# A change to a kernel

A Trainium2 kernel in Tile. Each change is traced through the code before it is run; then its result is given, and at the end why.

## The inputs

From the reference program:

~~~python
D_MODEL = 2048
BATCH = 1
SEQ = 256
DEPTH = 2
CHUNK = 64
N_MIXERS = 3
EPS = 1e-6
DA_HEAD_DIM = 128
DA_HEADS = D_MODEL // (2 * DA_HEAD_DIM)
DA_VALUE_DIM = 2 * DA_HEAD_DIM
Q_BLOCK = 128
S5_GROUP = 16
S5_GROUPS = D_MODEL // S5_GROUP
S5_STATE = 64
S5_DT_MIN = 0.001
S5_DT_MAX = 0.1
RET_QK_DIM = 256
RET_HEADS = D_MODEL // RET_QK_DIM
RET_V_DIM = 2 * RET_QK_DIM
ROPE_BASE = 10000.0
D_FF = 4 * D_MODEL
N_A = (DEPTH + N_MIXERS - 1) // N_MIXERS
N_B = (DEPTH + N_MIXERS - 2) // N_MIXERS
N_C = DEPTH // N_MIXERS
F32 = jnp.float32
DEPTH_2 = 1
FOX_HEAD_DIM = 128
FOX_WIDTH = D_MODEL // 2
FOX_HEADS = FOX_WIDTH // FOX_HEAD_DIM
RWKV_HEAD_DIM = 64
RWKV_WIDTH = D_MODEL // 2
RWKV_HEADS = RWKV_WIDTH // RWKV_HEAD_DIM
DECAY_LORA = max(32, int(round(D_MODEL ** 0.5 * 1.8 / 32)) * 32)
AAA_LORA = max(32, int(round(D_MODEL ** 0.5 * 1.8 / 32)) * 32)
RMS_EPS = 1e-6
GN_EPS = 64e-5
L2_EPS = 1e-12
FOX_COLS = sum(FOX_SIZES)
RWKV_COLS = sum(RWKV_SIZES)
def setup_inputs(seed=0):
    out = dict(first_inputs(seed))
    for name, value in second_inputs(seed + 1).items():
        if name != "x":
            out[name + "_2"] = value
    return out
def setup_inputs(seed=0):
    import zlib
    import numpy as np
    out = dict(_drawn_inputs(seed))
    spreads = {}
    factors = {'a_subln': 3.411,
     'b_a_re': 64.0,
     'b_a_im': 30.12,
     'b_log_dt': 36.576,
     'b_b_re': 41.192,
     'b_b_im': 44.288,
     'b_c_re': 42.984,
     'b_c_im': 45.912,
     'fox_forget_bias_2': 21.92,
     'rwkv_w2_2': 4.965,
     'rwkv_a0_2': 5.784,
     'rwkv_r_k_2': 3.746,
     'rwkv_ln_w_2': 4.389,
     'rwkv_ln_b_2': 8.0}
    for name, (base, spread) in spreads.items():
        noise = np.random.default_rng([zlib.crc32(name.encode()), seed]).standard_normal(out[name].shape)
        drawn = base * np.exp(spread * noise) if base else spread * noise
        out[name] = __import__('jax').numpy.asarray(drawn.astype(out[name].dtype))
    for name, factor in factors.items():
        out[name] = (out[name] * factor).astype(out[name].dtype)
    return out
~~~

## The kernel

This version passes the check below. Parts that the changes do not touch are left out, as marked.

~~~python
import math
from contextlib import ExitStack
import numpy as np
import concourse.bass as bass
import concourse.tile as tile
from concourse import bacc as _bacc
from concourse import mybir
from concourse.bass_utils import run_bass_kernel_spmd
F32 = mybir.dt.float32
F32R = mybir.dt.float32r
I32 = mybir.dt.int32
AF = mybir.ActivationFunctionType
ALU = mybir.AluOpType
AX = mybir.AxisListType
PSUM = bass.MemoryType.PSUM
P = 128
D = 2048
T = 256
KC = D // P
NEG = -1.0e30
class Core:
    def __init__(self, ctx, tc, I):
        self.tc, self.nc, self.I = tc, tc.nc, I
        nc = tc.nc
        pool = lambda name, bufs, **k: ctx.enter_context(tc.tile_pool(reuse_waits="tile", name=name, bufs=bufs, **k))
        self.const = pool("const", 1)
        self.raw = pool("raw", 3)
        self.wh = pool("wh", 4)
        self.wl = pool("wl", 4)
        self.hp = pool("hp", 1)
        self.sm = pool("sm", 3)
        self.acc = pool("acc", 4, space=PSUM)
        self.ps = pool("ps", 4, space=PSUM)
# ... lines 34 to 40 stand in the diff
            while self.fill:
                try:
                    next(self.fill[0])
# ... lines 44 to 49 stand in the diff
                pass
        self.credit = 0.0
    def unit(self, ap):
        nc = self.nc
        w = self.raw.tile(list(ap.shape), F32, name="wraw")
        nc.sync.dma_start(w, ap)
        nk = ap.shape[1] // 2
        out = []
        for i in range(2):
# ... lines 59 to 61 left out
            self.split(h, l, src)
            out.append((h, l))
        return out
    def split(self, h, l, src):
        self.nc.scalar.copy(h, src)
        self.nc.vector.tensor_tensor(l, src, h.bitcast(F32), op=ALU.subtract)
    def bank(self, name="acc"):
        return self.acc.tile([P, 512], F32, name=name)
    def pst(self, name="ps"):
        return self.ps.tile([P, 512], F32, name=name)
    def dense_a(self, act, wap, kgs, evac, banks=None, first=True, last=True, kc0=0):
        nc = self.nc
        ah, al = act
        t = banks or [self.bank(), self.bank()]
        kgs = list(kgs)
        for kg in kgs:
            u = self.unit(wap(kg))
            for k4 in range(4):
                h, l = u[k4 // 2]
                k = kg * 4 + k4 - kc0
                k2 = k4 % 2
                st = first and kg == kgs[0] and k4 == 0
                en = last and kg == kgs[-1] and k4 == 3
                for tb in range(2):
                    sl = slice(tb * P, (tb + 1) * P)
                    nc.tensor.matmul(t[tb], lhsT=ah[:, k, sl], rhs=h[:, k2], start=st, stop=False)
                    nc.tensor.matmul(t[tb], lhsT=ah[:, k, sl], rhs=l[:, k2], start=False, stop=False)
                    nc.tensor.matmul(t[tb], lhsT=al[:, k, sl], rhs=h[:, k2], start=False, stop=en)
            self.tick()
        if evac:
            for tb in range(2):
                evac(tb, t[tb])
        return t
    def dense_b(self, act, wap, nkg, widths, evac):
        nc = self.nc
        ah, al = act
        nb = (len(widths) + 1) // 2
        t = [self.bank() for _ in range(nb)]
        for kg in range(nkg):
# ... lines 101 to 103 left out
            for kk in range(nk):
# ... lines 105 to 108 left out
                for m, w in enumerate(widths):
                    o = t[m // 2][:w, (m % 2) * T:(m % 2) * T + T]
                    cs = slice(c, c + w)
# ... lines 112 to 120 left out
    def rsqrt(self, v, w):
        nc = self.nc
        y = self.sm.tile([P, w], F32, name="rs_y")
        q = self.sm.tile([P, w], F32, name="rs_q")
# ... lines 125 to 132 left out
    def rstd(self, ss, n, eps, w):
        v = self.sm.tile([P, w], F32, name="rs_v")
        self.nc.vector.tensor_scalar(v, ss, 1.0 / n, eps, op0=ALU.mult, op1=ALU.add)
        return self.rsqrt(v, w)
    def load_gain(self, ap):
        g = self.raw.tile([P, D], F32, name="wraw")
        self.nc.sync.dma_start(g, ap.partition_broadcast(P))
        return g
# ... lines 141 to 182 stand in the diff
        def up(g):
            ah = ap.tile([P, 8, T], F32R, name="aT_h")
            al = ap.tile([P, 8, T], F32R, name="aT_l")
            for pn in range(2):
                def evac(banks, pn=pn):
                    for b in range(2):
                        r = tp.tile([P, 512], F32, name="m_r")
                        nc.scalar.activation(r, banks[b], AF.Relu)
                        nc.vector.tensor_tensor(r, r, r, op=ALU.mult)
                        ks = slice(pn * 4 + b * 2, pn * 4 + b * 2 + 2)
# ... lines 193 to 214 stand in the diff
        sp = c.enter_context(tc.tile_pool(reuse_waits="tile", name="da_s", bufs=2))
        lp = cp.tile([P, 4, P], F32, name="lp")
        nc.sync.dma_start(lp, I["a_lambda"].partition_broadcast(P))
        mask = cp.tile([P, 384], F32, name="da_mask")
        nc.sync.dma_start(mask, I["da_mask"])
        sub = cp.tile([P, 2], F32, name="subln")
        nc.sync.dma_start(sub, I["a_subln"])
        nc.vector.tensor_scalar(sub, sub, 0.8, None, op0=ALU.mult)
        l2 = cp.tile([P, 2], F32, name="l2")
        for i in range(2):
            j = cp.tile([P, P], F32, name="lj")
            nc.vector.tensor_tensor(j, lp[:, 2 * i], lp[:, 2 * i + 1], op=ALU.mult)
            nc.vector.tensor_reduce(l2[:, i:i + 1], j, axis=AX.X, op=ALU.add)
        nc.scalar.activation(l2, l2, AF.Exp)
        nlam = cp.tile([P, 1], F32, name="nlam")
        nc.vector.tensor_tensor(nlam, l2[:, 1:2], l2[:, 0:1], op=ALU.subtract)
        nc.vector.tensor_scalar(nlam, nlam, -(0.8 - 0.6 * math.exp(0.0)), None, op0=ALU.add)
        oh = cp.tile([P, KC, T], F32R, name="oT_h")
# ... lines 233 to 247 stand in the diff
                head = hp * 2 + hh
                ng = sp.tile([P, 4], F32, name="da_ng")
                sm = sp.tile([P, 4], F32, name="da_sm")
                pr = []
                for t in range(2):
                    m = hh * 2 + t
                    s = k.pst()
                    nc.tensor.matmul(s[:, 0:128], lhsT=q[:, m, 0:128], rhs=kk[:, m, 0:128], start=True, stop=True, skip_group_check=True)
                    nc.tensor.matmul(s[:, 128:384], lhsT=q[:, m, 128:256], rhs=kk[:, m], start=False, stop=True, skip_group_check=True)
                    ss = sp.tile([P, 384], F32, name="da_ss%d" % t)
                    for qb, sl in ((0, slice(0, 128)), (1, slice(128, 384))):
# ... lines 259 to 269 stand in the diff
                for qb, sl in ((0, slice(0, 128)), (1, slice(128, 384))):
                    nc.vector.tensor_scalar(pr[0][:, sl], pr[0][:, sl], sm[:, qb:qb + 1], None, op0=ALU.mult)
                    nc.vector.scalar_tensor_tensor(pd[:, sl], pr[1][:, sl], sm[:, 2 + qb:3 + qb], pr[0][:, sl], op0=ALU.mult, op1=ALU.add)
                tp = k.pst()
                for i in range(3):
                    nc.tensor.transpose(tp[:, i * P:(i + 1) * P], pd[:, i * P:(i + 1) * P], k.ident)
                pT = sp.tile([P, 384], F32, name="da_pT")
                nc.scalar.copy(pT, tp[:, :384])
                o = k.pst()
                vs = slice(hh * 256, hh * 256 + 256)
                nc.tensor.matmul(o[:, 0:256], lhsT=pT[:, 0:128], rhs=v[:, 0, vs], start=True, stop=True, skip_group_check=True)
                nc.tensor.matmul(o[:, 256:512], lhsT=pT[:, 128:256], rhs=v[:, 0, vs], start=False, stop=False, skip_group_check=True)
                nc.tensor.matmul(o[:, 256:512], lhsT=pT[:, 256:384], rhs=v[:, 1, vs], start=False, stop=True, skip_group_check=True)
                s2 = sp.tile([P, 2], F32, name="da_s2")
                junk = sp.tile([P, 256], F32, name="da_j")
                for qb in range(2):
                    nc.scalar.activation(junk, o[:, qb * 256:qb * 256 + 256], AF.Square, accum_out=s2[:, qb:qb + 1])
                r = k.rstd(s2, 256, 1e-6, 2)
                y = sp.tile([P, 2, 256], F32, name="da_y")
                for qb in range(2):
                    nc.scalar.activation(y[:, qb], o[:, qb * 256:qb * 256 + 256], AF.Copy, scale=r[:, qb:qb + 1])
                tp = k.pst()
                for vc in range(2):
                    for qb in range(2):
                        nc.tensor.transpose(tp[:, vc * 256 + qb * P:vc * 256 + qb * P + P], y[:, qb, vc * P:(vc + 1) * P], k.ident)
                for vc in range(2):
                    kc = head * 2 + vc
# ... lines 297 to 305 stand in the diff
class S5:
    def __init__(self, k, dram, gain):
        self.k, self.gain = k, gain
        self.E = dram.tile([NB, P, 16, P], F32, name="s5_E")
        self.F = dram.tile([NB, P, 8, 2, P], F32, name="s5_F")
        self.T = dram.tile([NB, P, 16, P], F32, name="s5_T")
        self.A8 = dram.tile([P, 4, 64], F32, name="s5_A8")
# ... lines 313 to 378 left out
    def tables(self):
        with ExitStack() as c:
            pool = lambda n: c.enter_context(self.k.tc.tile_pool(reuse_waits="tile", name=n, bufs=1, side="right"))
            self.cp, self.wp = pool("s5_c"), pool("s5_w")
            yield from self.table_steps()
    def table_steps(self):
        k, I = self.k, self.k.I
# ... lines 386 to 388 left out
        def tmp():
            cnt[0] += 1
            return self.cp.tile([P, 64], F32, name="s5_t%d" % (cnt[0] % 16))
        def keep(n, w=64):
            return self.cp.tile([P, w], F32, name="s5_" + n)
# ... lines 394 to 396 left out
        for gp in range(2):
# ... lines 398 to 472 left out
        for b in range(NB):
# ... lines 474 to 502 left out
            for gp in range(2):
                hs = slice(gp * 64, gp * 64 + 64)
                v.tensor_copy(bd[hs, :, :, gp], e[hs, :, :, 7].rearrange("p r a c -> p a r c"))
            kt = k.pst()
            for gq in range(2):
                for qd in range(4):
                    pr = gq * 4 + qd
                    for ri in range(2):
                        nc.tensor.matmul(kt[qd * 32:qd * 32 + 32, gq * P:gq * P + P], lhsT=bd[:, pr, ri].rearrange("p g c -> p (g c)"),
                                         rhs=g[:, ri, pr, 0:8].rearrange("p t c -> p (t c)"), start=gq == 0 and ri == 0, stop=ri == 1, skip_group_check=True)
            yield
            nc.scalar.copy(ks[:, :, 1], kt[:, :256].rearrange("p (a n) -> p a n", a=2))
            for gq in range(2):
                v.scalar_tensor_tensor(ks[:, gq, 1, 0:16], dm, dp[:, b * 2 + gq:b * 2 + gq + 1], ks[:, gq, 1, 0:16], op0=ALU.mult, op1=ALU.add)
            yield
            kf = ks.rearrange("p a z n -> p a (z n)")
            for i in range(SG):
                nc.sync.dma_start(self.T[b, i * 16:i * 16 + 16].rearrange("c (a q) n -> q c a n", a=2), kf[:, :, P - 16 * i:2 * P - 16 * i])
                if i % 2:
# ... lines 522 to 527 stand in the diff
        self.et = []
        self.xc = ExitStack()
        xp = lambda n: self.xc.enter_context(k.tc.tile_pool(reuse_waits="tile", name=n, bufs=1, side="right"))
        kp = xp("sm_k")
        ld = lambda n, shape, src: (lambda t: (k.nc.sync.dma_start(t, src), t)[1])(kp.tile(shape, F32, name="sx_" + n))
        self.gt = kp.tile([P, 512], F32, name="sx_gain")
        for qd in range(4):
            k.nc.sync.dma_start(self.gt[qd * 32:qd * 32 + 32], self.gain[qd * 512:qd * 512 + 512].partition_broadcast(32))
# ... lines 536 to 553 stand in the diff
        with ExitStack() as c:
            pool = lambda c, n, b: c.enter_context(tc.tile_pool(reuse_waits="tile", name=n, bufs=b))
            cp = pool(c, "sm_c", 1)
            A8 = cp.tile([P, 2, 2, 64], F32, name="sx_A8")
            nc.sync.dma_start(A8.rearrange("p a b n -> p (a b) n"), self.A8)
            U = cp.tile([P, 32, P], F32, name="sx_U")
            S = cp.tile([P, 2, 64, NCH + 1], F32, name="sx_S")
            v.memset(S[:, :, :, 0:1], 0.0)
            c2 = ExitStack()
            hp = pool(c2, "sm_h", 1)
            ep = pool(c2, "sm_e", 2)
            r = k.row_rstd()
            rb = k.pst()
            for tb in range(2):
                rd = cp.tile([P, SG], F32, name="sx_rd%d" % tb)
                v.tensor_scalar(rd, self.ds, r[:, tb:tb + 1], None, op0=ALU.mult)
                nc.tensor.matmul(rb[:, 0:SG], lhsT=self.sel[:, tb], rhs=rd, start=tb == 0, stop=tb == 1)
            r8 = cp.tile([P, SG], F32, name="sx_r8")
            v.tensor_copy(r8, rb[:, 0:SG])
            hg = hp.tile([P, 32, SG, 16], F32, name="sx_hg")
            def normed(lo, hi):
                cs = slice(lo * 16, hi * 16)
                sp = lambda z: z.rearrange("p (g c) -> p g c", c=16)
                for j in range(SG):
                    v.scalar_tensor_tensor(hg[:, lo:hi, j], sp(self.x8[:, j, cs]), r8[:, j:j + 1], sp(self.gt[:, cs]), op0=ALU.mult, op1=ALU.mult)
# ... lines 579 to 622 left out
            for i in range(10):
                if i == 1:
                    normed(8, 16)
                if i == 2:
                    normed(16, 32)
                    self.xc.close()
                    fp = self.rc.enter_context(tc.tile_pool(reuse_waits="tile", name="sm_f", bufs=1, side="right"))
                    fb = [fp.tile([P, 4, 2, 256], F32, name="sx_f%d" % n) for n in range(2)]
# ... lines 631 to 635 left out
                    in_u(i)
                if 0 < i < 9:
                    sums(i - 1)
                if i > 1:
                    to_s(i - 2)
                if i >= 5:
                    go(c0, 9)
            c2.close()
            gp_ = pool(c, "sm_g", 1)
            g8 = gp_.tile([P, SG, 512], F32, name="sx_g8")
            gh = k.hp.tile([P, KC, T], F32R, name="hT_h")
            gl_ = k.hp.tile([P, KC, T], F32R, name="hT_l")
            f = gp_.tile([P, 4, 2, 256], F32, name="sx_f2")
            nc.gpsimd.memset(f, 0.0)
            fb.append(f)
            load_f(2)
            def load_t(b):
# ... lines 653 to 655 left out
            def y_in(b, t, tt):
                for gl in range(4):
                    for qd in range(4):
                        nc.tensor.matmul(t[qd * 32:qd * 32 + 32, gl * P:gl * P + P], lhsT=U[:, b * 4 + gl, qd * 32:qd * 32 + 32],
                                         rhs=tt[:, (gl // 2 * 4 + qd) * 2 + gl % 2], start=gl == 0, stop=False, skip_group_check=True)
            def y_states(b, t):
                for gq in range(2):
                    for qd in range(4):
                        pr = gq * 4 + qd
# ... lines 665 to 683 left out
            val, gate = [k.bank(), k.bank()], [k.bank(), k.bank()]
# ... lines 685 to 688 left out
            t = k.pst()
            y_in(0, t, load_t(0))
            for b in range(8):
                y_states(b, t)
                if b < 7:
                    t = k.pst()
                    y_in(b + 1, t, load_t(b + 1))
                if b < 3:
                    go(c1, (20, 20, 3 * NCH)[b])
                if b % 2:
                    to_g(b // 2)
                elif b:
                    kg = b // 2 - 1
                    k.dense_a(act, w(0), [kg], None, banks=val, first=kg == 0, last=False)
# ... lines 703 to 715 stand in the diff
                else:
                    val = k.dense_a(act, w(nb), range(4), None)
                    k.dense_a(act, w(4 + nb), range(4), evac)
FB = dict(q=0, k=2, v=4, za=6, r=8, kr=10, vr=12, zb=14, ga=16, gb=20)
KAPPA = math.exp(-0.5)
class Hybrid:
    def __init__(self, k, ctx, dram):
        self.k, self.tc, self.nc, self.I = k, k.tc, k.nc, k.I
        self.dram = dram
        pool = lambda n, b: ctx.enter_context(k.tc.tile_pool(reuse_waits="tile", name=n, bufs=b))
        self.cp = pool("hy_c", 1)
        self.op = pool("hy_o", 1)
        nc, I, cp = self.nc, self.I, self.cp
        ld = lambda n, shape: (lambda t: (nc.sync.dma_start(t, I[n]), t)[1])(cp.tile(shape, F32, name="h_" + n))
        self.vec = ld("h_vec", [P, 11, 8])
        self.muw = ld("h_muw", [P, 2])
        self.fb = ld("h_fb", [P, 1])
        self.ones = ld("h_ones", [P, P])
        self.mask = ld("h_mask", [P, P])
        self.d0 = ld("h_d0", [P, 512])
        self.cm = ld("h_cm", [P, 384])
        self.ob = self.op.tile([P, 8, T], F32, name="obT")
        self.oa = self.op.tile([P, 8, T], F32, name="oaT")
        self.wd = cp.tile([96, T], F32, name="h_wd")
        self.ad = cp.tile([96, T], F32, name="h_ad")
        self.LA = cp.tile([P, 2, T], F32, name="h_LA")
        self.RA = cp.tile([P, 2, T], F32, name="h_RA")
        self.geps = cp.tile([P, 1], F32, name="h_geps")
        nc.vector.memset(self.geps, 64e-5)
    def blk(self, name, i):
        w = self.I["h_w_in"]
        return lambda kg: w[FB[name] + i, kg]
# ... lines 748 to 806 left out
    def quad(self, q, cols):
# ... lines 808 to 811 left out
        sl = slice(i0, i0 + 2)
        r, kr, vr = (c[:, sl] for c in cols)
        vec = lambda i, m: self.vec[:, i, 2 * q + m:2 * q + m + 1]
        W = lambda n: wp.tile([P, 2, T], F32, name="w_" + n)
# ... lines 816 to 818 left out
        sg, a = W("sg"), W("a")
# ... lines 820 to 827 left out
        kk, t1, t2 = W("kk"), W("t1"), W("t2")
        for m in range(2):
            v.tensor_scalar(kk[:, m], kr[:, m], vec(6, m), None, op0=ALU.mult)
        TT(t1, kk, kk, op=ALU.mult)
# ... lines 832 to 836 left out
        TT(kk, kk, t1, op=ALU.mult)
# ... lines 838 to 843 left out
        bs = k.pst()
        nc.tensor.matmul(bs, lhsT=self.ones, rhs=fl(t2), start=True, stop=True)
# ... lines 846 to 848 left out
        v.tensor_tensor_scan(fl(L), self.d0, fl(sg), 0.0, op0=ALU.mult, op1=ALU.add)
        TT(sg, L, sg, op=ALU.subtract)
        eP, eX, eN = W("eP"), sg, t1
        sc.activation(eP, L, AF.Exp, scale=-KAPPA)
        sc.activation(eX, sg, AF.Exp, scale=-KAPPA)
        sc.activation(eN, L, AF.Exp, scale=KAPPA)
# ... lines 855 to 857 left out
        TT(a, kk, a, op=ALU.mult)
# ... lines 859 to 867 left out
        TT(ch(eN, full), ch(eN, full), eC.broadcast_to([P, 2, 4, 64]), op=ALU.mult)
# ... lines 869 to 907 left out
        pr = mp.tile([32, 256], F32, name="r_pr")
# ... lines 909 to 928 left out
        for hh in range(2):
            a0, b0 = slice(hh * 64, hh * 64 + 32), slice(hh * 64 + 32, hh * 64 + 64)
            for m in range(2):
                for c in range(4):
                    o = (m * 4 + c) * 32
                    nc.tensor.matmul(t[b0, o:o + 32], lhsT=GB[a0, m, c, 0, 32:64], rhs=T11[a0, m * 4 + c], start=True, stop=True,
                                     skip_group_check=True, tile_position=(hh * 64, hh * 64 + 32))
# ... lines 936 to 940 left out
        for hh in range(2):
            a0, b0 = slice(hh * 64, hh * 64 + 32), slice(hh * 64 + 32, hh * 64 + 64)
            for m in range(2):
                for c in range(4):
                    o = (m * 4 + c) * 32
                    nc.tensor.matmul(t[a0, o:o + 32], lhsT=Ws[b0, o:o + 32], rhs=XT[b0, m, c, 32:64], start=True, stop=True,
                                     skip_group_check=True, tile_position=(hh * 64 + 32, hh * 64))
# ... lines 948 to 998 left out
        sc.activation(fl(t3), vb, AF.Sqrt, bias=self.geps, scale=1.0 / 64.0)
# ... lines 1000 to 1004 left out
    def fox_cols(self, hT, p):
        k, nc = self.k, self.nc
        out = {}
        for n in ("q", "k"):
            t = self.fp.tile([P, 4, T], F32, name="f_" + n)
            out[n] = t
            def evac(banks, t=t, n=n):
                for b in range(2):
                    nc.scalar.activation(t[:, 2 * b:2 * b + 2], banks[b].rearrange("p (m t) -> p m t", m=2), AF.Copy,
                                         scale=P ** -0.5 if n == "q" else 1.0)
# ... lines 1015 to 1019 left out
    def fox(self, p, f):
        k, nc = self.k, self.nc
        v, sc = nc.vector, nc.scalar
        sp = self.sp
        for j in range(4):
            h = p * 4 + j
            s = k.pst()
            q, kk = f["q"], f["k"]
# ... lines 1028 to 1030 left out
            bs = slice(32 * (h % 4), 32 * (h % 4) + 2)
# ... lines 1032 to 1036 left out
            ng = sp.tile([P, 2], F32, name="f_ng")
            sm = sp.tile([P, 2], F32, name="f_sm")
# ... lines 1039 to 1059 left out
    def run(self):
        k, nc, tc, I = self.k, self.nc, self.tc, self.I
        v = nc.vector
        hT = k.hT
        sd = [self.dram.tile([4, 2, P, 512], F32, name="h_s" + n) for n in "ab"]
        with ExitStack() as c:
            P_ = lambda n, b: c.enter_context(tc.tile_pool(reuse_waits="tile", name=n, bufs=b))
            gp = P_("hy_g", 2)
            with ExitStack() as c1:
                self.small(hT, c1.enter_context(tc.tile_pool(reuse_waits="tile", name="hy_u0", bufs=1)))
            with ExitStack() as c1:
                P1 = lambda n, b: c1.enter_context(tc.tile_pool(reuse_waits="tile", name=n, bufs=b))
# ... lines 1072 to 1098 left out
            for n, o, mi in (("za", self.oa, None), ("zb", self.ob, 3)):
                oh = op.tile([P, 8, T], F32R, name=n + "_h")
                ol = op.tile([P, 8, T], F32R, name=n + "_l")
                og.append((oh, ol))
                for pn in range(2):
# ... lines 1104 to 1115 left out
                    k.dense_b(hT, self.blk(n, pn), 4, [P] * 4, evac)
            mh = k.hp.tile([P, KC, T], F32R, name="hT_h")
            ml = k.hp.tile([P, KC, T], F32R, name="hT_l")
            for pn in range(4):
                ts = [None, None]
                for i, wn in ((0, "h_w_pf"), (1, "h_w_pr")):
                    def evac(banks, i=i, pn=pn):
                        for b in range(2):
# ... lines 1124 to 1126 left out
                            v.tensor_tensor(t, banks[b], g, op=ALU.mult)
                            if i == 0:
                                ts[b] = t
                            else:
                                o = slice(pn * 4 + 2 * b, pn * 4 + 2 * b + 2)
                                v.tensor_tensor(t, t, ts[b], op=ALU.add)
# ... lines 1133 to 1138 stand in the diff
    v = nc.vector
    with ExitStack() as ctx:
        k = Core(ctx, tc, I)
        dram = ctx.enter_context(tc.tile_pool(reuse_waits="tile", name="dram", bufs=1, space=bass.MemoryType.DRAM))
        xd = dram.tile([T, D], F32, name="x_keep")
        rows = lambda ap: ap.rearrange("(b p) d -> p b d", p=P)
        blk = lambda tb, nb: (slice(None), tb, slice(nb * 512, nb * 512 + 512))
        def xpool(c):
            k.x = c.enter_context(tc.tile_pool(reuse_waits="tile", name="xp", bufs=1)).tile([P, 2, D], F32, name="x_sb")
# ... lines 1148 to 1216 stand in the diff
            m = Hybrid(k, c, dram).run()
        with ExitStack() as c:
            xpool(c)
            nc.sync.dma_start(k.x, rows(xd))
            k.new_stats()
# ... lines 1222 to 1231 stand in the diff
            for nb in range(4):
                for tb in range(2):
                    o = k.x[blk(tb, nb)]
                    if tb:
                        nc.scalar.activation(o, o, AF.Copy, scale=r[:, tb:tb + 1])
                    else:
                        v.tensor_scalar(o, o, r[:, tb:tb + 1], None, op0=ALU.mult)
                    nc.sync.dma_start(rows(out)[blk(tb, nb)], o)
def retile(w):
    kk, n = w.shape
    return np.ascontiguousarray(w.reshape(kk // 512, 4, P, n // 512, 512).transpose(3, 0, 2, 1, 4))
def layout(a):
# ... lines 1244 to 1246 left out
    o["norm_mix"], o["norm_mlp"], o["norm_final"] = f["norm_mix"], f["norm_mlp"], f["norm_final"]
# ... lines 1248 to 1250 left out
    o["a_w_out"] = retile(f["a_w_out"][0])
    o["mlp_w1"] = np.stack([retile(f["mlp_w1"][i]) for i in range(2)])
    o["mlp_w2"] = np.stack([retile(f["mlp_w2"][i]) for i in range(2)])
# ... lines 1254 to 1309 left out
~~~

## The check

Each version is built for the chip and then run in the instruction-level simulator with its race detector on. The run must end, and the outputs must be finite and agree with the reference within bounds. A version can fail by a data race, a semaphore race, a deadlock, NaN or inf, wrong values, a read of memory that it has not written, or a refusal by the build. The simulator fills memory that was never written with NaN and refuses most reads of bytes that still belong to an earlier tile. Tile gives a tile its slot at its first write; tiles of one tag take their slots in the order in which the code first writes them, while other ready work may be reordered; a deadlock over slots is found when the kernel is built. The race detector takes semaphore waits and drains, with what follows from them, as order. Queue order serves between TensorE's matmuls and transposes, except in the row-tile case below; on another engine it does not order a compute instruction's write after an earlier compute instruction's read, whatever the distance. It also counts as data races, when nothing orders them, two engines on one PSUM bank and 32-partition quadrant, reads included; two matmuls from different row tiles of one tiling mode into one bank and quadrant; and two Pool instructions in which different Q7 cores both read or both write the same 16 partitions, the cores being counted from each operand's start partition. A wait on an engine's compute instruction covers its earlier compute instructions. Most reads of SBUF or PSUM bytes last written under another tensor's name are refused, padding included.

## Change 1, to the kernel above

~~~diff
--- before.py
+++ after.py
@@ -34,7 +34,11 @@
         self.ident = self.const.tile([P, P], F32, name="ident")
         nc.sync.dma_start(self.ident, I["ident"])
         self.fill, self.rate, self.credit = [], 1.0, 0.0
+        self.pend = []
+        self.ones = self.const.tile([P, P], F32, name="ones")
+        nc.vector.memset(self.ones, 1.0)
     def tick(self):
+        self.flush()
         self.credit += self.rate
         while self.credit >= 1.0:
             self.credit -= 1.0
@@ -44,6 +48,9 @@
                     break
                 except StopIteration:
                     self.fill.pop(0)
+    def flush(self):
+        while self.pend:
+            self.pend.pop(0)()
     def drain(self):
         while self.fill:
             for _ in self.fill.pop(0):
@@ -141,42 +148,59 @@
     def new_stats(self):
         self.ss = self.sm.tile([P, 2, 4], F32, name="n_ss")
     def stat(self, tb, nb):
-        j = self.yp.tile([P, 512], F32, name="n_y")
+        j = self.yp.tile([P, 512], F32, name="n_j", bufs=1)
         self.nc.scalar.activation(j, self.x[:, tb, nb * 512:(nb + 1) * 512], AF.Square, accum_out=self.ss[:, tb, nb:nb + 1])
     def row_rstd(self):
         s = self.sm.tile([P, 2], F32, name="n_s")
         self.nc.vector.tensor_reduce(s, self.ss, axis=AX.X, op=ALU.add)
         return self.rstd(s, D, 1e-6, 2)
-    def norm(self, gain):
-        r = self.row_rstd()
-        def normed(y, tb, cs):
-            self.nc.vector.scalar_tensor_tensor(y, self.x[:, tb, cs], r[:, tb:tb + 1], gain[:, cs], op0=ALU.mult, op1=ALU.mult)
-        return self.norm_with(normed)
-    def norm_with(self, normed):
-        nc = self.nc
-        h = self.hp.tile([P, KC, T], F32R, name="hT_h")
-        l = self.hp.tile([P, KC, T], F32R, name="hT_l")
-        for c in range(4):
-            cs = slice(c * 512, (c + 1) * 512)
-            for tb in range(2):
-                y = self.yp.tile([P, 512], F32, name="n_y")
-                normed(y, tb, cs)
-                t = self.pst()
-                for j in range(4):
-                    nc.tensor.transpose(t[:, j * P:(j + 1) * P], y[:, j * P:(j + 1) * P], self.ident)
-                o = (slice(None), slice(c * 4, c * 4 + 4), slice(tb * P, tb * P + P))
-                self.split(h[o], l[o], t.rearrange("p (k t) -> p k t", k=4))
-        return h, l
-    def add_x(self, tb, nb, bank, last=True, hook=None):
+    def gain_block(self, ap, nb, pool=None, name="n_g"):
+        g = (pool or self.yp).tile([P, 512], F32, name=name)
+        self.nc.sync.dma_start(g, ap[nb * 512:nb * 512 + 512].partition_broadcast(P))
+        return g
+    def start_norm(self, gain, pool=None):
+        pool = pool or self.hp
+        self.new_stats()
+        h = pool.tile([P, KC, T], F32R, name="hT_h")
+        l = pool.tile([P, KC, T], F32R, name="hT_l")
+        self.hT = h, l
+        g = [self.gain_block(gain, nb) for nb in range(2)]
+        def hook(tb, nb):
+            self.stat(tb, nb)
+            y = self.yp.tile([P, 512], F32, name="n_y", bufs=3)
+            self.nc.vector.tensor_tensor(y, self.x[:, tb, nb * 512:nb * 512 + 512], g[nb], op=ALU.mult)
+            if tb and nb < 2:
+                g.append(self.gain_block(gain, nb + 2))
+            self.pend.append(lambda: self.turn(y, tb, nb, lambda o, t: self.split(h[o], l[o], t)))
+            if tb and nb == 3:
+                self.pend.append(self.end_norm)
+        return hook
+    def turn(self, y, tb, nb, put):
+        t = self.pst()
+        for j in range(4):
+            self.nc.tensor.transpose(t[:, j * P:(j + 1) * P], y[:, j * P:(j + 1) * P], self.ident)
+        put((slice(None), slice(nb * 4, nb * 4 + 4), slice(tb * P, tb * P + P)), t.rearrange("p (k t) -> p k t", k=4))
+    def end_norm(self):
+        self.r = self.row_rstd()
+    def spread(self, r, out):
+        d = self.yp.tile([P, T], F32, name="n_d", bufs=1)
+        t = self.pst()
+        for tb in range(2):
+            sl = slice(tb * P, tb * P + P)
+            self.nc.vector.tensor_scalar(d[:, sl], self.ident, r[:, tb:tb + 1], None, op0=ALU.mult)
+            self.nc.tensor.matmul(t[:, sl], lhsT=self.ones, rhs=d[:, sl], start=tb == 0, stop=tb == 1, skip_group_check=True)
+        self.nc.scalar.copy(out, t[:, 0:T])
+    def add_x(self, tb, nb, bank, hook=None, scale=None):
         o = self.x[:, tb, nb * 512:(nb + 1) * 512]
-        self.nc.vector.tensor_tensor(o, o, bank, op=ALU.add)
-        if last:
-            self.stat(tb, nb)
-            if hook:
-                hook(tb, nb)
-def mlp(k, gain, w1, w2, before_last=None, hook=None):
+        if scale is None:
+            self.nc.vector.tensor_tensor(o, o, bank, op=ALU.add)
+        else:
+            self.nc.vector.scalar_tensor_tensor(o, bank, scale[:, tb:tb + 1], o, op0=ALU.mult, op1=ALU.add)
+        if hook:
+            hook(tb, nb)
+def mlp(k, w1, w2, last):
     nc, tc = k.nc, k.tc
-    hT = k.norm(k.load_gain(gain))
+    hT = k.hT
     with ExitStack() as c:
         ap = c.enter_context(tc.tile_pool(reuse_waits="tile", name="mlp_a", bufs=2))
         tp = c.enter_context(tc.tile_pool(reuse_waits="tile", name="mlp_t", bufs=3))
@@ -193,22 +217,21 @@
                         k.split(ah[:, ks], al[:, ks], r.rearrange("p (k t) -> p k t", k=2))
                 k.dense_b(hT, lambda kg: w1[g * 2 + pn, kg], 4, [P] * 4, evac)
             return ah, al
-        def down(g, a):
+        def down(g, a, hook=None):
             for nb in range(4):
-                k.dense_a(a, lambda kg: w2[nb, kg], [g * 2, g * 2 + 1], lambda tb, bk: k.add_x(tb, nb, bk, g == 7, hook), kc0=g * 8)
+                k.dense_a(a, lambda kg: w2[nb, kg], [g * 2, g * 2 + 1], lambda tb, bk: k.add_x(tb, nb, bk, hook, r2), kc0=g * 8)
         prev = up(0)
+        r2 = ap.tile([P, 2], F32, name="m_r2", bufs=1)
+        nc.vector.tensor_tensor(r2, k.r, k.r, op=ALU.mult)
         for g in range(1, 8):
             cur = up(g)
             down(g - 1, prev)
             prev = cur
-        if before_last:
-            before_last()
-        k.new_stats()
-        down(7, prev)
-def diff_attention(k):
+        down(7, prev, last())
+def diff_attention(k, last):
     nc, tc, I = k.nc, k.tc, k.I
     w = I["a_w_in"]
-    hT = k.norm(k.load_gain(I["norm_mix"][0]))
+    hT = k.hT
     with ExitStack() as c:
         cp = c.enter_context(tc.tile_pool(reuse_waits="tile", name="da_c", bufs=1))
         qp = c.enter_context(tc.tile_pool(reuse_waits="tile", name="da_q", bufs=2))
@@ -233,15 +256,24 @@
         ol = cp.tile([P, KC, T], F32R, name="oT_l")
         for hp in range(4):
             v = qp.tile([P, 2, 512], F32, name="da_v")
-            k.dense_a(hT, lambda kg: w[8 + hp, kg], range(4), lambda tb, bk: nc.scalar.copy(v[:, tb], bk))
+            k.dense_a(hT, lambda kg: w[8 + hp, kg], range(4), lambda tb, bk: nc.scalar.activation(v[:, tb], bk, AF.Copy, scale=k.r[:, tb:tb + 1]))
+            if hp == 0:
+                rb = cp.tile([P, T], F32, name="da_rb")
+                k.spread(k.r, rb)
+                rq = cp.tile([P, 4], F32, name="da_rq")
+                nrq = cp.tile([P, 4], F32, name="da_nrq")
+                nc.vector.tensor_scalar(rq[:, 0:2], k.r, P ** -0.5, None, op0=ALU.mult)
+                nc.vector.tensor_copy(rq[:, 2:4], rq[:, 0:2])
+                nc.vector.tensor_scalar(nrq, rq, -1.0, None, op0=ALU.mult)
             q = qp.tile([P, 4, T], F32, name="da_qT")
             kk = qp.tile([P, 4, T], F32, name="da_kT")
             def eq(banks):
                 for b in range(2):
-                    nc.scalar.activation(q[:, 2 * b:2 * b + 2], banks[b].rearrange("p (m t) -> p m t", m=2), AF.Copy, scale=P ** -0.5)
+                    nc.scalar.copy(q[:, 2 * b:2 * b + 2], banks[b].rearrange("p (m t) -> p m t", m=2))
             def ek(banks):
                 for b in range(2):
-                    nc.scalar.copy(kk[:, 2 * b:2 * b + 2], banks[b].rearrange("p (m t) -> p m t", m=2))
+                    nc.vector.tensor_tensor(kk[:, 2 * b:2 * b + 2], banks[b].rearrange("p (m t) -> p m t", m=2),
+                                            rb.unsqueeze(1).broadcast_to([P, 2, T]), op=ALU.mult)
             k.dense_b(hT, lambda kg: w[hp, kg], 4, [P] * 4, eq)
             k.dense_b(hT, lambda kg: w[4 + hp, kg], 4, [P] * 4, ek)
             for hh in range(2):
@@ -259,11 +291,11 @@
                         nc.vector.tensor_tensor_reduce(ss[:, sl], s[:, sl], mask[:, sl], 1.0, 3 * NEG, op0=ALU.add, op1=ALU.max,
                                                        accum_out=ng[:, 2 * t + qb:2 * t + qb + 1])
                     pr.append(ss)
-                nc.vector.tensor_scalar(ng, ng, -1.0, None, op0=ALU.mult)
+                nc.vector.tensor_tensor(ng, ng, nrq, op=ALU.mult)
                 for t in range(2):
                     for qb, sl in ((0, slice(0, 128)), (1, slice(128, 384))):
                         j = 2 * t + qb
-                        nc.scalar.activation(pr[t][:, sl], pr[t][:, sl], AF.Exp, bias=ng[:, j:j + 1], accum_out=sm[:, j:j + 1])
+                        nc.scalar.activation(pr[t][:, sl], pr[t][:, sl], AF.Exp, bias=ng[:, j:j + 1], scale=rq[:, j:j + 1], accum_out=sm[:, j:j + 1])
                 nc.vector.reciprocal(sm, sm)
                 nc.vector.tensor_scalar(sm[:, 2:4], sm[:, 2:4], nlam, None, op0=ALU.mult)
                 pd = sp.tile([P, 384], F32, name="da_pd")
@@ -297,9 +329,9 @@
                     sl = slice(vc * 256, vc * 256 + 256)
                     nc.scalar.activation(oh[:, kc], tp[:, sl], AF.Copy, scale=sub[:, vc:vc + 1])
                     nc.vector.scalar_tensor_tensor(ol[:, kc], tp[:, sl], sub[:, vc:vc + 1], oh[:, kc].bitcast(F32), op0=ALU.mult, op1=ALU.subtract)
-        k.new_stats()
+        hook = last()
         for nb in range(4):
-            k.dense_a((oh, ol), lambda kg: I["a_w_out"][nb, kg], range(4), lambda tb, bk: k.add_x(tb, nb, bk))
+            k.dense_a((oh, ol), lambda kg: I["a_w_out"][nb, kg], range(4), lambda tb, bk: k.add_x(tb, nb, bk, hook))
 SG = 8
 NCH = T // SG
 NB = 8
@@ -522,6 +554,8 @@
                     yield
     def before(self):
         k = self.k
+        k.drain()
+        k.new_stats()
         self.rc = ExitStack()
         rp = lambda n, b: self.rc.enter_context(k.tc.tile_pool(reuse_waits="tile", name=n, bufs=b, side="right"))
         self.ep = rp("sm_E", 3)
@@ -536,18 +570,20 @@
         self.sel = ld("sel", [P, 2, P], k.I["s5_sel"])
         self.ds = ld("ds", [P, SG], k.I["s5_dsel"])
         self.x8 = xp("sm_x").tile([P, SG, 512], F32, name="sx_x8")
+        return self.hook
     def load_e(self, b):
         t = self.ep.tile([P, 16, P], F32, name="sx_E")
         self.k.nc.sync.dma_start(t, self.E[b])
         return t
     def hook(self, tb, nb):
+        self.k.stat(tb, nb)
         for b in [nb] * (nb == 3) if tb else [nb - 1] * (nb > 0):
             for h in range(2):
                 o = b * 32 + h * 16
                 self.k.nc.sync.dma_start(self.x8[o:o + 16], self.k.x[:, h, b * 512:b * 512 + 512])
         if tb and nb < 3:
             self.et.append(self.load_e(nb))
-    def mixer(self):
+    def mixer(self, last):
         k, I = self.k, self.k.I
         nc, tc = k.nc, k.tc
         v = nc.vector
@@ -703,13 +739,13 @@
                     k.dense_a(act, w(4), [kg], None, banks=gate, first=kg == 0, last=False)
             self.rc.close()
             sp = pool(c, "sm_s", 2)
-            k.new_stats()
+            hook = last()
             for nb in range(4):
                 def evac(tb, bk):
                     sg = sp.tile([P, 512], F32, name="sx_sg")
                     nc.scalar.activation(sg, bk, AF.Sigmoid)
                     v.tensor_tensor(sg, val[tb], sg, op=ALU.mult)
-                    k.add_x(tb, nb, sg)
+                    k.add_x(tb, nb, sg, hook)
                 if nb == 0:
                     k.dense_a(act, w(0), [3], None, banks=val, first=False)
                     k.dense_a(act, w(4), [3], evac, banks=gate, first=False)
@@ -1133,6 +1169,52 @@
                                 k.split(mh[:, o], ml[:, o], t.rearrange("p (m t) -> p m t", m=2))
                     k.dense_b(og[i], lambda kg: I[wn][pn, kg], 2, [P] * 4, evac)
         return mh, ml
+class Final:
+    def __init__(self, k, I, ctx):
+        self.k, self.I, self.ctx = k, I, ctx
+    def before(self):
+        k, I = self.k, self.I
+        nc = k.nc
+        k.new_stats()
+        self.s2 = k.const.tile([P, 2, 4], F32, name="n_s2")
+        fp = self.fp = self.ctx.enter_context(k.tc.tile_pool(reuse_waits="tile", name="fin", bufs=1, side="right"))
+        self.z = fp.tile([P, KC, T], F32, name="n_z")
+        def hook(tb, nb):
+            o = k.x[:, tb, nb * 512:nb * 512 + 512]
+            k.stat(tb, nb)
+            if tb == 0:
+                self.g = [k.gain_block(I["norm_final"], nb, fp), k.gain_block(I["h_gain"], nb, fp, "n_g2")]
+            nc.vector.tensor_tensor(o, o, self.g[0], op=ALU.mult)
+            j = k.yp.tile([P, 512], F32, name="n_j", bufs=1)
+            nc.scalar.activation(j, o, AF.Square, accum_out=self.s2[:, tb, nb:nb + 1])
+            y = k.yp.tile([P, 512], F32, name="n_y", bufs=3)
+            nc.vector.tensor_tensor(y, o, self.g[1], op=ALU.mult)
+            k.pend.append(lambda: k.turn(y, tb, nb, lambda o, t: nc.scalar.copy(self.z[o], t)))
+        return hook
+    def run(self):
+        k = self.k
+        nc, v = k.nc, k.nc.vector
+        r = k.row_rstd()
+        q = k.sm.tile([P, 2], F32, name="f_q")
+        v.tensor_reduce(q, self.s2, axis=AX.X, op=ALU.add)
+        v.tensor_tensor(q, q, r, op=ALU.mult)
+        v.tensor_tensor(q, q, r, op=ALU.mult)
+        r2 = k.rstd(q, D, 1e-6, 2)
+        v.tensor_tensor(r2, r2, r, op=ALU.mult)
+        k.flush()
+        rb = self.fp.tile([P, T], F32, name="n_rb")
+        k.spread(r2, rb)
+        h = k.hp.tile([P, KC, T], F32R, name="hT_h")
+        l = k.hp.tile([P, KC, T], F32R, name="hT_l")
+        k.hT = h, l
+        for c in range(8):
+            o = slice(2 * c, 2 * c + 2)
+            v.tensor_tensor(self.z[:, o], self.z[:, o], rb.unsqueeze(1).broadcast_to([P, 2, T]), op=ALU.mult)
+            k.split(h[:, o], l[:, o], self.z[:, o])
+        for nb in range(4):
+            for tb in range(2):
+                o = k.x[:, tb, nb * 512:nb * 512 + 512]
+                nc.scalar.activation(o, o, AF.Copy, scale=r[:, tb:tb + 1])
 ALL = (1, 2, 3, 4, 5, 6, 7)
 def emit(tc, I, out, stages=ALL):
     nc = tc.nc
@@ -1148,69 +1230,49 @@
             k.yp = c.enter_context(tc.tile_pool(reuse_waits="tile", name="yp", bufs=2))
         def done():
             nc.sync.dma_start(rows(out), k.x)
+        first = stages[0]
         with ExitStack() as cx:
             xpool(cx)
-            k.new_stats()
-            for nb in range(4):
-                for tb in range(2):
-                    nc.sync.dma_start(k.x[blk(tb, nb)], rows(I["x"])[blk(tb, nb)])
-                    k.stat(tb, nb)
+            def stage(n, gain, pool=None):
+                return k.start_norm(gain, pool) if n in stages else k.new_stats() or k.stat
+            def load(hook, nbs):
+                bs = [(tb, nb) for nb in nbs for tb in range(2)]
+                for b in bs:
+                    nc.sync.dma_start(k.x[blk(*b)], rows(I["x"])[blk(*b)])
+                for b in bs:
+                    hook(*b)
+            last = {}
+            last[1] = lambda: stage(1, I["norm_mix"][0])
+            last[2] = lambda: stage(2, I["norm_mlp"][0])
+            s5 = S5(k, dram, I["norm_mix"][1])
+            last[3] = s5.before if 3 in stages else lambda: stage(3, None)
+            def mlp1():
+                hp = cx.enter_context(tc.tile_pool(reuse_waits="tile", name="hp2", bufs=1, side="right"))
+                return stage(4, I["norm_mlp"][1], hp)
+            last[4] = mlp1
+            f = Final(k, I, cx)
+            last[5] = f.before if 5 in stages else lambda: stage(6, I["h_gain"])
+            hook = last[first]()
+            load(hook, [0])
+            k.flush()
+            k.pend.append(lambda: load(hook, [1, 2, 3]))
+            if first in (3, 5):
+                k.flush()
             if 1 in stages:
-                diff_attention(k)
-            s5 = None
+                diff_attention(k, last[2])
             if 3 in stages:
-                s5 = S5(k, dram, I["norm_mix"][1])
                 k.fill.append(s5.tables())
                 k.rate = 1.8
             if 2 in stages:
-                def before():
-                    k.drain()
-                    s5 and s5.before()
-                mlp(k, I["norm_mlp"][0], I["mlp_w1"][0], I["mlp_w2"][0], before, s5 and s5.hook)
-            elif s5:
-                k.drain()
-                s5.before()
-                for tb in range(2):
-                    for nb in range(4):
-                        s5.hook(tb, nb)
-            if s5:
-                s5.mixer()
-            gc = cx.enter_context(ExitStack())
-            gains = []
-            s2 = k.const.tile([P, 2, 4], F32, name="n_s2")
-            def load_gains():
-                gp = gc.enter_context(tc.tile_pool(reuse_waits="tile", name="fgains", bufs=1, side="right"))
-                for n in ("norm_final", "h_gain"):
-                    g = gp.tile([P, D], F32, name="fg_" + n)
-                    nc.sync.dma_start(g, I[n].partition_broadcast(P))
-                    gains.append(g)
-            def stat2(tb, nb):
-                y = k.yp.tile([P, 512], F32, name="n_y")
-                v.tensor_tensor(y, k.x[blk(tb, nb)], gains[0][:, nb * 512:nb * 512 + 512], op=ALU.mult)
-                nc.scalar.activation(y, y, AF.Square, accum_out=s2[:, tb, nb:nb + 1])
+                mlp(k, I["mlp_w1"][0], I["mlp_w2"][0], last[3])
+            if 3 in stages:
+                s5.mixer(last[4])
             if 4 in stages:
-                mlp(k, I["norm_mlp"][1], I["mlp_w1"][1], I["mlp_w2"][1], load_gains, stat2)
-            elif 5 in stages:
-                load_gains()
-                for nb in range(4):
-                    for tb in range(2):
-                        stat2(tb, nb)
+                mlp(k, I["mlp_w1"][1], I["mlp_w2"][1], last[5])
             if 5 in stages:
-                r = k.row_rstd()
-                q = k.sm.tile([P, 2], F32, name="f_q")
-                v.tensor_reduce(q, s2, axis=AX.X, op=ALU.add)
-                v.tensor_tensor(q, q, r, op=ALU.mult)
-                v.tensor_tensor(q, q, r, op=ALU.mult)
-                r2 = k.rstd(q, D, 1e-6, 2)
-                def normed(y, tb, cs):
-                    o = k.x[:, tb, cs]
-                    v.scalar_tensor_tensor(o, o, r[:, tb:tb + 1], gains[0][:, cs], op0=ALU.mult, op1=ALU.mult)
-                    v.scalar_tensor_tensor(y, o, r2[:, tb:tb + 1], gains[1][:, cs], op0=ALU.mult, op1=ALU.mult)
-                k.hT = k.norm_with(normed)
-                nc.sync.dma_start(rows(xd), k.x)
-            elif 6 in stages:
-                nc.sync.dma_start(rows(xd), k.x)
-                k.hT = k.norm(k.load_gain(I["h_gain"]))
+                f.run()
+            k.flush()
+            nc.sync.dma_start(rows(xd), k.x)
             if 6 not in stages:
                 return done()
         with ExitStack() as c:
@@ -1222,10 +1284,11 @@
             g = c.enter_context(tc.tile_pool(reuse_waits="tile", name="fgain", bufs=1)).tile([P, D], F32, name="fg_out")
             nc.sync.dma_start(g, I["h_fgain"].partition_broadcast(P))
             def scale(tb, nb):
+                k.stat(tb, nb)
                 if 7 in stages:
                     v.tensor_tensor(k.x[blk(tb, nb)], k.x[blk(tb, nb)], g[:, nb * 512:nb * 512 + 512], op=ALU.mult)
             for nb in range(4):
-                k.dense_a(m, lambda kg: I["h_w_out"][nb, kg], range(4), lambda tb, bk: k.add_x(tb, nb, bk, hook=scale))
+                k.dense_a(m, lambda kg: I["h_w_out"][nb, kg], range(4), lambda tb, bk: k.add_x(tb, nb, bk, scale))
             if 7 not in stages:
                 return done()
             r = k.row_rstd()
~~~

### Trace

1. The diff in order.
- Core: `pend`, `flush` called from `tick`, and `ones` (512 B in `const`).
- Norm: `norm`/`norm_with` go. `start_norm` hooks are added with `yp` tags `n_j` (1 buf), `n_y` (3), `n_g` (2) and `n_d` (1), plus `turn`, `end_norm`, `spread`, and `add_x` with a scale.
- `mlp`: reads `k.hT` and scales the down product by `r2`.
- Attention: scales v by `k.r`, k by `rb` and the softmax by `rq`, `nrq`.
- S5: `before` now drains and resets stats, `hook` stats, and `mixer` calls `last()`, which opens `hp2`.
- `Final`: pool `fin` (`n_z`, `n_g`, `n_g2`, `n_rb`) and `n_s2`.
- `emit`: x is loaded in two parts, and the final `scale` hook stats itself.

2. Does the first matmul read an unwritten `hT`? `load(hook, [0])` makes y(0,0) and y(1,0), and `k.flush()` turns both, so k = 0..3 is written for both row blocks. `dense_a` kg=0 reads `ah[:, 0..3]`. Its `tick` then flushes the load of blocks 1..3, the six turns and `end_norm`. Trip kg=1 reads k = 4..7, already written in code order, and kg=3 reads 12..15. `k.r` exists before the first `evac`, which follows all four ticks. This closes for attention.

3. Can six `n_y` tiles in three slots lock? The deferred load calls six hooks before any turn. The fourth y waits for the four transposes of the first. Those need only y, `ident` and one of four `ps` banks, and four turns can run before a further bank is needed. Nothing in them waits on the fourth y. `n_g` has two slots: g[2] waits on y(0,0) and y(1,0), and g[3] waits on y(0,1) and y(1,1), both among the first writable tiles. No cycle.

4. Does holding `k.r` starve the `sm` pool? `row_rstd` returns through `rsqrt`, whose `rs_y` tile has three slots. `k.r` stays live through the hp=3 v evacuation, while each head calls `k.rstd(s2, 256, 1e-6, 2)`. Two slots remain, and slots come from a free pool, so head 2 can take head 0's. The return line of `rsqrt` is left out. No cycle shows.

5. Attention algebra. v is scaled per token row. k columns get `rb`. q stays raw, and the exponent is rq·(s+mask) − rq·max, with rq = r·P^-0.5 > 0, so the maximum carries over. Index j = 2t+qb picks rq[0:2] repeated, which is r of block qb. The masked −1e30 times rq stays finite. `ek` has one PSUM input and one SBUF input, which is legal.

6. `spread`: d = I·r, and ones.T @ d puts r[m] on every partition. The first matmul has `start=True`. The second has `start=False` on columns 128..255, whose bits the first cleared, so it overwrites. That agrees with the Trainium skill's PSUM page on `first_mm` clearing the bank's bits.

7. `mlp`: relu(r·z)² = r²·relu(z)², so scaling the down result by `r2` = r·r is right. `r2` is assigned before any `down` call. The turns of nb=3 must flush at the first tick of `up(0)`. `dense_b`'s tick line is left out, and its kg=0 reads only k 0..3.

8. `Final`: `n_ss` sums x² before the gain and `n_s2` sums (x·g)². q·r·r is the second sum, and r2·r scales z. `k.flush()` precedes the reads of z. x is multiplied by r last and only then sent to `xd`. `h` and `l` are in `k.hp`, which outlives `cx`. Values close.

9. Lifetimes. `start_norm` in attention allocates `hT_h` again in the single `hp` slot after the last projection has read the old one. In the mixer `act` holds `k.hp`, so the new pair sits in `hp2`, opened after `self.rc.close()`. Order of opening and closing on the right side closes.

10. Does the space still fit? Persistent bytes per partition, new version:
- `const` 512+512 = 1024.
- `raw` 3·8192 = 24576.
- `wh` and `wl`: each half of a [P,4,512] unit is 4096, so 4·4096·2 = 32768. The allocation line is left out, but `nk = ap.shape[1] // 2` gives the half.
- `hp` 2·16384 = 32768.
- `x_sb` 16384.
- `yp` 2048+6144+4096+1024 = 13312, formerly 4096.
Sum: 120832.

11. Start of the mixer, with `hg` allocated and `xc`, `rc` open:
- `sm_c`: A8 1024, U 16384, S 2·64·33·4 = 16896, three small tiles 96, so at least 34400.
- `hg` 32·8·16·4 = 16384.
- `sm_E` 3·8192 = 24576.
- `sm_k` 2048+1024+32 = 3104.
- `x8` 16384.
Total: 120832+34400+16384+24576+3104+16384 = 215680. The Trainium skill's SBUF page gives 224 KiB less 16 KiB of descriptor scratch, about 208 KiB = 212992. The sum is 2688 over, before `sm` and `sm_e`. The version before had 9728 less, 205952, leaving 7040 for those pools, so it agrees with that limit.

12. End of the mixer, with `rc` closed: 120832 + 34400 + `sm_g` (16384+8192 = 24576) + `sm_s` 4096 + `hp2` 32768 = 216672, which is 3680 over. Without `hp2` it was far below.

13. Last `down` of the second `mlp`: 120832 + `hp2` 32768 + `mlp_a` (2·8192·2 = 32768) + `mlp_t` 6144 + `fin` (16384+4096+1024 = 21504) = 214016, 1024 over before the small pools. Three separate peaks pass the stated figure by small amounts. The figure is given as approximate, which is the weak point of this finding.

14. Weighing. Dataflow, slots and algebra close on the printed lines. What remains is space: `yp` grows by 9216 bytes under an already tight mixer, and `hp2` and `fin` come on top. A refusal for space would come at build, ahead of any run. The forecast is a build refusal, held with moderate confidence. If a few KiB more are available than stated, the riskiest new access is the fourth `n_y` write of the deferred load, closed by the independent transposes of step 3.

Verdict before the run: the build refuses it (chance of passing: 42 in 100).

### Result

The version was refused by the build.

~~~text
ValueError: Not enough space for pool "sm_h" with 16 kb per partition, max_allocated=0 in MemoryType.SB. There was 11.625 kb per partition left
  Pool allocated at kernel.py:591
  line 1370, in kernel: emit(tc, ins, out)
  line 1222, in emit: with ExitStack() as ctx:
~~~

## Trying a fix

Step 11 found it: `sm_h` is the 16384-byte `hg`, and the message's 11.625 kb is 11904 bytes. Restoring the 9728 added bytes makes room again. Steps 12 and 13 name two later peaks; `sm_g` beside the right-side pools is another, likewise over.

~~~diff
--- before.py
+++ after.py
@@ -678,5 +678,5 @@
                     go(c0, 9)
             c2.close()
-            gp_ = pool(c, "sm_g", 1)
+            gp_ = pool(c2, "sm_g", 1)
             g8 = gp_.tile([P, SG, 512], F32, name="sx_g8")
             gh = k.hp.tile([P, KC, T], F32R, name="hT_h")
@@ -739,4 +739,5 @@
                     k.dense_a(act, w(4), [kg], None, banks=gate, first=kg == 0, last=False)
             self.rc.close()
+            c2.close()
             sp = pool(c, "sm_s", 2)
             hook = last()
@@ -1184,5 +1185,5 @@
             k.stat(tb, nb)
             if tb == 0:
-                self.g = [k.gain_block(I["norm_final"], nb, fp), k.gain_block(I["h_gain"], nb, fp, "n_g2")]
+                self.g = [k.gain_block(I[n], nb) for n in ("norm_final", "h_gain")]
             nc.vector.tensor_tensor(o, o, self.g[0], op=ALU.mult)
             j = k.yp.tile([P, 512], F32, name="n_j", bufs=1)
@@ -1228,5 +1229,6 @@
         def xpool(c):
             k.x = c.enter_context(tc.tile_pool(reuse_waits="tile", name="xp", bufs=1)).tile([P, 2, D], F32, name="x_sb")
-            k.yp = c.enter_context(tc.tile_pool(reuse_waits="tile", name="yp", bufs=2))
+            k.yc = c.enter_context(ExitStack())
+            k.yp = k.yc.enter_context(tc.tile_pool(reuse_waits="tile", name="yp", bufs=2))
         def done():
             nc.sync.dma_start(rows(out), k.x)
@@ -1249,4 +1251,5 @@
             def mlp1():
                 hp = cx.enter_context(tc.tile_pool(reuse_waits="tile", name="hp2", bufs=1, side="right"))
+                k.yp = cx.enter_context(tc.tile_pool(reuse_waits="tile", name="yp2", bufs=2, side="right"))
                 return stage(4, I["norm_mlp"][1], hp)
             last[4] = mlp1
@@ -1267,4 +1270,5 @@
                 mlp(k, I["mlp_w1"][0], I["mlp_w2"][0], last[3])
             if 3 in stages:
+                k.yc.close()
                 s5.mixer(last[4])
             if 4 in stages:
~~~

The message implies 211200 bytes for the listed tiles. Closing `yp` brings the `hg` peak to 202368 and the `sm_g` peak to 207456; closing `sm_g` brings the mixer's end to 192096. Sharing `n_g` brings the last `down` to 209920, about 1.2 KiB free. Risks: `sm_e`, a left-out pool above `sm_g`, and the 512 bytes of `ones` in `Hybrid`. Passing is the likelier outcome. Chance of passing: 77 in 100.

The patched version passed the check.

The run confirms the SBUF fault and, on the simulator though not on a chip, that the patched version fits and agrees with the reference. The patch cures the fault: bytes are really freed, and the change's aims stay. It gives up keeping `yp` open during the mixer; after `sm_g` closes, `sm_s` may reuse its bytes and so wait on their readers. No hunk was tested alone. `Hybrid`, named as a risk, fits too. The forecast also rested on left-out lines: the size of `sm_e`, a pool above `sm_g`, and the mixer making no use of `yp` between its closing and `yp2`.

## Why change 1 failed

An open pool must fit in what the pools open beside it leave; that is the build's own rule, and the Trainium skill's SBUF page gives about 208 KiB usable per partition. Before the change `yp` held only two `n_y` buffers, 4096 bytes, and `const` had no `ones`. That small lasting share was what let the mixer fit at `sm_h` and at `sm_g`.

On a chip. The build refuses this version, so no program exists and nothing reaches a chip.

The trace in hindsight. The forecast was right, and step 11 decided it. Its excess left out `sm` and `sm_e`; `sm`, padding and unseen tiles likely fill the 1792 bytes between its figure and the build's.

False: step 10, "`const` 512+512 = 1024": `n_s2` adds 32 bytes, so at least 1056. Step 13, "`mlp_a` (2·8192·2 = 32768)", omits `m_r2`, 8 bytes before padding.

Step 12 takes the mixer only after `rc` closes. While `sm_E`, `sm_f` and `sm_g` are open together the printed tiles come to 220768 bytes, the largest of the peaks counted; before the change they came to 211040. The refusal came earlier, so the unpatched version reached none of the later peaks. The patched version relieves them all and passes.

Step 4 rested on the hidden return of `rsqrt`, step 7 on `dense_b`'s hidden tick, and step 10 on the hidden allocation in `unit`. So step 14 says too much with "Dataflow, slots and algebra close on the printed lines".

To carry over. When a change adds a lasting pool, or tags or buffers to a pool that stays open through many stages, add the bytes to every peak reached while that pool is open, small pools included, here the mixer at `sm_h` and again at `sm_g`, and compare with about 208 KiB per partition.
